# A change to a kernel

A Trainium2 kernel in raw Bass. Each change is traced through the code before it is run; then its result is given, and at the end why.

## The inputs

From the reference program:

~~~python
D_MODEL = 1024
BATCH = 1
SEQ = 1024
DEPTH = 1
N_MEM = 256
GM_GROUPS = 4
GM_DIM = 128
GM_CHUNK = 128
GM_WIDTH = GM_GROUPS * GM_DIM
DN_HEADS = 4
DN_DK = 128
DN_DV = 128
DN_CHUNK = 64
CONV_W = 4
DN_QK = DN_HEADS * DN_DK
DN_V = DN_HEADS * DN_DV
MIX_WIDTH = GM_WIDTH + DN_V
D_FF = 4 * D_MODEL
XA_HEADS = 4
XA_DIM = D_MODEL // XA_HEADS
EPS = 1e-6
IN_SIZES = (GM_WIDTH, GM_WIDTH, DN_QK, DN_QK, DN_V, DN_V, DN_HEADS, DN_HEADS)
D_IN = 2 * GM_WIDTH + 2 * DN_QK + 2 * DN_V + 2 * DN_HEADS
D_MIX = D_MODEL
W_POOL = D_MIX // 4
W_SCONV = D_MIX // 4
W_CONF = D_MIX // 4
W_ATTN = D_MIX // 4
POOL_WINDOWS = (2, 4, 8, 16)
N_POOL_GROUPS = len(POOL_WINDOWS)
POOL_GROUP = W_POOL // N_POOL_GROUPS
SCONV_K = 3
CONF_K = 31
N_HEADS = 4
HEAD_V = W_ATTN // N_HEADS
HEAD_QK = HEAD_V // 2
SPLIT_SIZES = (W_POOL, W_SCONV, W_SCONV, W_SCONV, W_CONF, W_CONF, W_ATTN, W_ATTN, W_ATTN)
D_IN_2 = sum(SPLIT_SIZES)
D_FF_2 = ((8 * D_MODEL + 3 * 256 - 1) // (3 * 256)) * 256
def setup_inputs(seed=0):
    out = dict(first_inputs(seed))
    for name, value in second_inputs(seed + 1).items():
        if name != "x":
            out[name + "_2"] = value
    return out
def setup_inputs(seed=0):
    import zlib
    import numpy as np
    out = dict(_drawn_inputs(seed))
    spreads = {}
    factors = {'gm_ln_g': 8.0,
     'gm_ln_b': 7.494,
     'gm_bs': 5.808,
     'dn_onorm': 5.759,
     'norm_xa': 8.0,
     'norm_mem': 8.0,
     'norm_ffn': 2.83,
     'conf_dw_b_2': 5.957,
     'conf_ln_g_2': 3.995,
     'conf_ln_b_2': 8.0,
     'q_norm_g_2': 8.0,
     'k_norm_g_2': 8.0,
     'lam_q1_2': 41.648,
     'lam_k1_2': 41.424,
     'lam_q2_2': 6.651,
     'lam_k2_2': 178.248,
     'subln_g_2': 3.502,
     'pool_scale_2': 2.856,
     'norm2_g_2': 3.102,
     'rel_bias_2': 2.68}
    for name, (base, spread) in spreads.items():
        noise = np.random.default_rng([zlib.crc32(name.encode()), seed]).standard_normal(out[name].shape)
        drawn = base * np.exp(spread * noise) if base else spread * noise
        out[name] = __import__('jax').numpy.asarray(drawn.astype(out[name].dtype))
    for name, factor in factors.items():
        out[name] = (out[name] * factor).astype(out[name].dtype)
    return out
~~~

## The kernel

This version passes the check below. Parts that the changes do not touch are left out, as marked.

~~~python
from contextlib import ExitStack
import numpy as np
import concourse.bass as bass
from concourse import mybir
F32 = mybir.dt.float32
F32R = mybir.dt.float32r
ALU = mybir.AluOpType
ACT = mybir.ActivationFunctionType
AX = mybir.AxisListType
P = 128
D = 1024
KT = D // P
SEQ = 1024
HALF = 512
NB = SEQ // P
MEM = 256
# ... lines 17 to 19 left out
HEADS = 4
CONV_W = 4
FF1_CHUNKS = 4096 // CB
FF2_CHUNKS = 2816 // CB
XA_D = 256
# ... lines 25 to 38 left out
N_PARAMS = _at
# ... lines 40 to 72 left out
class Count:
    def __init__(self, sem, base=0):
        self.sem, self.base = sem, base
    def at(self, n):
# ... lines 77 to 83 stand in the diff
    def counter(name, start=1):
        counters.append(Count(main.enter_context(nc.semaphore(name)), start))
        return counters[-1]
    slab_raw = sb(main, "slab_raw", [P, 2, SLAB])
    slab_hi = sb(main, "slab_hi", [P, 2, SLAB], F32R)
    slab_lo = sb(main, "slab_lo", [P, 2, SLAB], F32R)
    ident = sb(main, "ident", [P, P])
    ones = sb(main, "ones", [P, P])
    par = sb(main, "par", [P, N_PARAMS])
    eps_tile = sb(main, "eps_tile", [P, 1])
    eps_col = eps_tile[:]
    xr = sb(main, "xr", [P, KT, SEQ])
    ps = main.enter_context(nc.psum_tensor("ps", [P, 8, HALF], F32))
    def param(name):
        a, b = PARAM_COLS[name]
        return par[:, a:b]
# ... lines 100 to 105 left out
    group_done = counter("group_done")
    bank_free = counter("bank_free", 9)
    loaded = counter("loaded", 0)
    stored = counter("stored")
    sq_ready = counter("sq_ready")
    sum_done = counter("sum_done")
    log_done = counter("log_done")
    rstd_done = counter("rstd_done")
    value_done = counter("value_done")
    hi_done = counter("hi_done")
    lo_done = counter("lo_done")
    a_step = counter("a_step")
# ... lines 118 to 123 stand in the diff
    gtri_ready = pair("gtri_ready")
    rows_done = pair("rows_done")
    grams_done = pair("grams_done")
    arg_ready = pair("arg_ready")
# ... lines 128 to 144 left out
        counter(n) for n in (
            "xa_score_done", "xa_max_done", "xa_bias_done", "xa_exp_done", "xa_inv_done", "xa_p_ready", "xa_pt_done", "xa_pt_ready", "xa_o_done", "xa_o_copied"))
    (pair_loaded, d_scores, d_biased, d_max, d_exp, d_inv, d_inv2, d_scaled, d_diff, d_turned, d_copied, d_out, d_stored) = (
        counter(n) for n in (
            "pair_loaded", "d_scores", "d_biased", "d_max", "d_exp", "d_inv", "d_inv2", "d_scaled", "d_diff", "d_turned", "d_copied", "d_out", "d_stored"))
    (gate_done, up_done, down_done, gate_read, silu_done, silu_scaled, relu_done, square_done, hid_hi, hid_ready) = (
        counter(n) for n in ("gate_done", "up_done", "down_done", "gate_read", "silu_done", "silu_scaled",
                             "relu_done", "square_done", "hid_hi", "hid_ready"))
    n_slabs = slabs.shape[0]
    def load_slab(sp, g, slot, check=True):
        if check:
            sp.wait_ge(slab_split.sem, g - 1)
        sp.dma_start(slab_raw[:, slot, :], slabs[bass.ds(g, 1)].rearrange("o p n -> p (o n)"))\
          .then_inc(slab_loaded[slot].sem, 16)
    def split_hi(act, g, g_half, slot):
        act.wait_ge(slab_loaded[slot].sem, 16 * g_half + 16)
        act.activation(slab_hi[:, slot, :], slab_raw[:, slot, :], ACT.Copy).then_inc(slab_hi_done.sem, 1)
    def split_lo(pool, g, slot):
        pool.wait_ge(slab_hi_done.sem, g + 1)
        pool.tensor_tensor(slab_lo[:, slot, :], slab_raw[:, slot, :], slab_hi[:, slot, :].bitcast(F32),
                           ALU.subtract).then_inc(slab_split.sem, 1)
# ... lines 166 to 171 stand in the diff
        def _(sp):
            sp.dma_start(ident[:], const("ident")).then_inc(loaded.sem, 16)
            sp.dma_start(par[:], params).then_inc(loaded.sem, 16)
            for k in range(KT):
                sp.dma_start(xr[:, k, :], x_t[:, k, :]).then_inc(loaded.sem, 16)
            for g in range(4):
                load_slab(sp, g, g % 2, check=g >= 2)
            sp.wait_ge(loaded.sem, 16 * (2 + KT))
        @block.scalar
        def _(act):
            for g in range(2):
                split_hi(act, g, 0, g)
        @block.gpsimd
        def _(pool):
            pool.memset(ones[:], 1.0)
            pool.memset(eps_tile[:], EPS)
            for g in range(2):
                split_lo(pool, g, g)
        @block.tensor
        def _(pe):
            for c, start in starts:
                if start:
                    pe.sem_inc(c.sem, start)
    loaded.advance(16 * (2 + KT))
    class Feed:
        def __init__(self, dst, src, gain=None, norm=None, tokens=SEQ):
# ... lines 198 to 201 left out
        def act_split(self, act):
            for k in range(KT):
                act.activation(self.dst[0][:, k, :], self.src[k], ACT.Copy,
                               scale=1.0 if self.gain is None else self.gain[:, k:k + 1]).then_inc(hi_done.sem, 1)
# ... lines 206 to 212 left out
        def act_root(self, act):
            rstd, rcol = self.norm["rstd"], self.norm["rcol"]
            for hf in range(self.n_half):
                act.wait_ge(sum_done.sem, sum_done.at(hf + 1))
                act.activation(rstd[:, hf * self.w:(hf + 1) * self.w], ps[:, 6 + hf, 0:self.w], ACT.Ln,
                               scale=1.0 / D, bias=eps_col).then_inc(log_done.sem, 1)
# ... lines 219 to 245 left out
        def dve_wait_root(self, dve):
            if self.norm:
                dve.wait_ge(rstd_done.sem, rstd_done.at(1 if self.norm["rcol"] is None else 2))
        def pe_sums(self, pe):
            total = self.norm["sum"]
            pe.wait_ge(value_done.sem, value_done.at(KT - 1))
            for hf in range(self.n_half):
                pe.matmul(ps[:, 6 + hf, 0:self.w], ones[:], total[:, hf * self.w:(hf + 1) * self.w],
                          start=True, stop=True).then_inc(sum_done.sem, 1)
            if self.norm["rcol"] is not None:
                for t in range(self.tokens // P):
                    mm = pe.matmul(ps[:, 5, t:t + 1], total[:, t * P:(t + 1) * P], ones[:, 0:1], start=True, stop=True)
                mm.then_inc(sum_done.sem, 1)
        def pe_wait_sums_read(self, pe):
            if self.norm:
                pe.wait_ge(log_done.sem, log_done.at(self.parts))
# ... lines 262 to 274 left out
        def advance(self):
            if self.dst:
                hi_done.advance(KT)
                lo_done.advance(KT)
            if self.norm:
                sq_ready.advance(KT)
                value_done.advance(KT - 1)
                sum_done.advance(self.parts)
# ... lines 283 to 289 stand in the diff
        plan = []
        at, done = first_slab, 0
        for seg in segments:
            token_major = seg.get("token_major", False)
            w = CB if token_major else min(tokens, HALF)
            groups = [(t, None) for t in range(tokens // P)] if token_major else \
                     [(m, h) for m in range(2) for h in range(tokens // w)]
# ... lines 297 to 310 stand in the diff
                            for parity in range(2):
                                step(eng, p, it * 2 + (head + parity), it + head // 2, parity)
                    if (n - head) % 2:
                        step(eng, p, n - 1, (n - 1) // 2, (n - 1) % 2)
            return run
        def slot_of(p, parity):
            return (p["base"] + parity) % 2
        def bank(p, parity, j):
            return (p["done"] + parity * len(p["groups"]) + j) % depth
# ... lines 320 to 330 left out
        def act_step(act, p, s, pair, parity):
# ... lines 332 to 336 left out
            if p.get("func"):
                for j in range(G):
                    act.wait_ge(bank_free.sem, bank_free.at(count(p, s, j)))
# ... lines 340 to 343 left out
        def dve_step(dve, p, s, pair, parity):
            if is_first(p, s):
                feed.dve_split(dve)
                feed.dve_wait_root(dve)
            if p.get("wait") and (not isinstance(s, int) or s == 0) and parity == 0:
                p["wait"](dve)
            for j, (a, h) in enumerate(p["groups"]):
# ... lines 351 to 358 left out
                ins.then_inc(bank_free.sem, 1)
        def pool_step(pool, p, s, pair, parity):
            split_lo(pool, s + (p["base"] + 2), slot_of(p, parity))
        def pe_step(pe, p, s, pair, parity):
            slot, w = slot_of(p, parity), p["w"]
            pe.wait_ge(slab_split.sem, s + (p["base"] + 1))
# ... lines 365 to 370 left out
            for j, (a, h) in enumerate(p["groups"]):
                if feed and p is plan[0] and isinstance(s, int) and s == 1 and j == 1:
                    feed.pe_wait_sums_read(pe)
                pe.wait_ge(bank_free.sem, bank_free.at(count(p, s, j) - depth))
                o = ps[:, bank(p, parity, j), 0:w]
                for i, (wp, ap) in enumerate(PASSES):
                    for k in range(KT):
                        flags = dict(start=(i == 0 and k == 0), stop=(i == 2 and k == KT - 1))
                        if p["token_major"]:
                            mm = pe.matmul(o, act_in[ap][:, k, a * P:(a + 1) * P],
                                           slab_of(wp, slot)[:, k * CB:(k + 1) * CB], **flags)
                        else:
                            mm = pe.matmul(o, slab_of(wp, slot)[:, k * CB + a * P:k * CB + (a + 1) * P],
                                           act_in[ap][:, k, h * w:(h + 1) * w], **flags)
                mm.then_inc(group_done.sem, 1)
        with nc.Block() as block:
            @block.sync
            def _(sp):
# ... lines 389 to 403 stand in the diff
        with nc.Block() as block:
            @block.gpsimd
            def _(pool):
                for n, u in enumerate(units):
                    if n >= 2:
                        pool.wait_ge(p_step.sem, p_step.at(n - 1))
                    pool.tensor_tensor(sq[n % 2], u["src"], u["src"], ALU.mult).then_inc(g_step.sem, 1)
            @block.tensor
            def _(pe):
                for n, u in enumerate(units):
                    pe.wait_ge(g_step.sem, g_step.at(n + 1))
                    if n >= 2:
                        pe.wait_ge(log_done.sem, log_done.at(n - 1))
                    pe.matmul(ps[:, n % 2, :], block_ones, sq[n % 2], start=True, stop=True)\
                      .then_inc(p_step.sem, 1)
            @block.scalar
            def _(act):
                for n, u in enumerate(units):
                    act.wait_ge(p_step.sem, p_step.at(n + 1))
                    if n >= 2:
                        act.wait_ge(v_step.sem, v_step.at(n - 1))
                    act.activation(root[n % 2], ps[:, n % 2, :], ACT.Sqrt if wide else ACT.Ln, scale=u["scale"],
                                   bias=eps_col).then_inc(log_done.sem, 1)
                    if wide:
                        continue
                    act.wait_ge(log_done.sem, log_done.at(n + 1))
                    act.activation(root[n % 2], root[n % 2], ACT.Exp, scale=-0.5).then_inc(rstd_done.sem, 1)
            @block.vector
            def _(dve):
                for n, u in enumerate(units):
                    if wide:
                        dve.wait_ge(log_done.sem, log_done.at(n + 1))
                        dve.reciprocal(root[n % 2], root[n % 2]).then_inc(rstd_done.sem, 1)
                    dve.wait_ge(rstd_done.sem, rstd_done.at(n + 1))
# ... lines 438 to 447 left out
    def conv(z, n_tiles, weight, taps, tmp, func, bias=None):
        with nc.Block() as block:
            @block.scalar
            def _(act):
                for i in range(n_tiles // 2):
                    for b in range(2):
                        t = i * 2 + b
                        act.wait_ge(a_step.sem, a_step.at(i * 4))
                        act.activation(tmp[:, b], z[:, t], ACT.Copy,
                                       scale=weight[:, (t + 1) * taps - 1:(t + 1) * taps]).then_inc(a_step.sem, 1)
                    for b in range(2):
                        t = i * 2 + b
                        act.wait_ge(v_step.sem, v_step.at(i * 2 * (taps - 1) + (b + 1) * (taps - 1)))
                        act.activation(z[:, t], tmp[:, b], func,
                                       bias=0.0 if bias is None else bias[:, t:t + 1]).then_inc(a_step.sem, 1)
# ... lines 463 to 480 left out
    qk = xr
    vv = mix[:, 0:4]
    gate = mix[:, 4:8]
    ya = mix[:, 8:12]
    small = mix[:, 12]
    h_stack = main.enter_context(ExitStack())
# ... lines 487 to 489 left out
    rstd = sb(h_stack, "h1_rstd", [P, SEQ])
    rcol = sb(h_stack, "h1_rcol", [P, NB])
    x_tiles = [xr[:, k] for k in range(KT)]
    gv = mix[:, 0:4].rearrange("p a n -> p (a n)").rearrange("p (t c) -> p t c", t=NB)
    dense(h, [dict(n=2, dst=ya, func=ACT.Gelu_apprx_tanh),
              dict(n=2, dst=gv, token_major=True, func=ACT.Gelu_apprx_tanh)],
          feed=Feed(h, x_tiles, param("norm_mix"),
# ... lines 497 to 505 left out
    with nc.Block() as block:
        gsum, gmean, gvar, grstd = (gstat[:, 32 * n:32 * n + 32] for n in range(4))
        @block.sync
        def _(sp):
            sp.dma_start(wT, gm_ws_t).then_inc(loaded.sem, 16)
            sp.dma_start(tri_s, const("tri")).then_inc(loaded.sem, 16)
            sp.dma_start(rows[0:1, 0:1024], row_params).then_inc(loaded.sem, 16)
            sp.wait_ge(loaded.sem, loaded.at(48))
        @block.vector
        def _(dve):
# ... lines 516 to 536 left out
            for t in range(NB):
                dve.wait_ge(p_step.sem, p_step.at(3 + t))
# ... lines 539 to 547 left out
        def _(act):
            act.wait_ge(v_step.sem, v_step.at(3))
            act.activation(gsq, gvn, ACT.Square).then_inc(a_step.sem, 1)
            act.wait_ge(v_step.sem, v_step.at(6))
            act.activation(grstd, gvar, ACT.Sqrt).then_inc(a_step.sem, 1)
        @block.tensor
        def _(pe):
            pe.wait_ge(v_step.sem, v_step.at(4))
            pe.matmul(ps[0:1, 0, 0:512], ones[:, 0:1], wT, start=True, stop=True).then_inc(p_step.sem, 1)
# ... lines 557 to 563 left out
            mm.then_inc(p_step.sem, 1)
            for t in range(NB):
# ... lines 566 to 568 left out
                    mm = pe.matmul(ps[:, 2 + t % 4, g * P:(g + 1) * P], gv[:, t, g * P:(g + 1) * P],
                                   wT[:, g * P:(g + 1) * P], start=True, stop=True)
                mm.then_inc(p_step.sem, 1)
    loaded.advance(48)
# ... lines 573 to 618 stand in the diff
    strict = sb(st, "strict", [P, P])
    levels = sb(st, "levels", [P, 7, P])
    state = sb(st, "state", [P, W])
    resid = sb(st, "resid", [P, W])
# ... lines 623 to 645 left out
        def _(sp):
            sp.dma_start(tri[:], const("tri")).then_inc(loaded.sem, 16)
            sp.dma_start(strict[:], const("strict")).then_inc(loaded.sem, 16)
            sp.dma_start(levels[:].rearrange("p l n -> p (l n)"), const("levels")).then_inc(loaded.sem, 16)
            sp.wait_ge(loaded.sem, loaded.at(48))
# ... lines 651 to 691 left out
        def _(pe):
            pe.wait_ge(v_step.sem, v_step.at(3))
            pe.wait_ge(loaded.sem, loaded.at(48))
            pe.matmul(ps[:, 0, 0:32], tri[:], g_log, start=True, stop=True)
            pe.matmul(ps[:, 1, 0:32], ones[:], g_log, start=True, stop=True).then_inc(p_step.sem, 1)
# ... lines 697 to 710 left out
    with nc.Block() as block:
# ... lines 712 to 767 left out
        def _(act):
            with act.Fori(0, n_it) as it:
# ... lines 770 to 774 left out
                for s in range(2):
                    act.wait_ge(turned[s].sem, turned[s].at(it * 2 + 1))
                    for h in range(HEADS):
                        last = act.activation(k_dec[s][:, hs(h)], ps[:, 3 * s, hs(h)], ACT.Copy,
                                              scale=scal(kd, it, s, h))
# ... lines 780 to 896 left out
        def _(sp):
            with sp.Fori(0, n_it) as it:
                for s in range(2):
                    sp.wait_ge(o_ready.sem, o_ready.at(it * 2))
                    sp.wait_ge(state_ready.sem, state_ready.at(it * 2))
                    sp.dma_start(heads(k_cur[s][:]), qk[:, 4:8, bass.ds(it * 256 + s * P, P)])\
                      .then_inc(block_loaded[s].sem, 16)
# ... lines 904 to 915 stand in the diff
            for k in range(KT):
                sp.dma_start(xr[:, k, :], src[:, k, :]).then_inc(loaded.sem, 16)
        def wait(dve):
            dve.wait_ge(loaded.sem, loaded.at(16 * KT))
        return start, wait
    start, wait = reload_x(x_t)
    dense(y, [dict(n=4, dst=xr, add=True, wait=wait)], before=start,
          feed=Feed(y, [(ya if t < 4 else qk)[:, t % 4] for t in range(KT)]))
# ... lines 924 to 929 stand in the diff
    q_t = sb(xa, "xa_q", [P, KT, SEQ])
    k_t = sb(xa, "xa_k", [P, KT, MEM])
    v_m = sb(xa, "xa_v", [P, 2, D])
    mem = scope()
    mem_x = sb(mem, "mem_x", [P, KT, MEM])
    m = (sb(mem, "mem_hi", [P, KT, MEM], F32R), sb(mem, "mem_lo", [P, KT, MEM], F32R))
    with nc.Block() as block:
        @block.sync
        def _(sp):
            sp.dma_start(mem_x[:], mem_t).then_inc(loaded.sem, 16)
            sp.wait_ge(loaded.sem, loaded.at(16))
# ... lines 941 to 943 left out
    dense(m, [dict(n=4, dst=k_t), dict(n=4, dst=v_m, token_major=True)], tokens=MEM,
          feed=Feed(m, [mem_x[:, k] for k in range(KT)], param("norm_mem"),
                    dict(squares=q_t[:, 6:8, 0:MEM], sum=q_t[:, 5, 0:MEM], rstd=mem_rstd[:], rcol=mem_rcol[:]),
                    tokens=MEM))
    mem.close()
    h_stack = scope()
    h = (sb(h_stack, "h2_hi", [P, KT, SEQ], F32R), sb(h_stack, "h2_lo", [P, KT, SEQ], F32R))
    rstd = sb(h_stack, "h2_rstd", [P, SEQ])
    dense(h, [dict(n=4, dst=q_t)],
          feed=Feed(h, x_tiles, param("norm_xa"),
                    dict(squares=q_t[:, 6:8], sum=q_t[:, 5], rstd=rstd[:], rcol=None)))
    h_stack.close()
    at = scope()
# ... lines 957 to 962 left out
    scale = XA_D ** -0.5
    with nc.Block() as block:
        @block.sync
        def _(sp):
            with sp.Fori(0, 2) as it:
                for s in range(2):
                    sp.wait_ge(xa_o_copied.sem, xa_o_copied.at(it * 8))
                    sp.dma_start(q_h[:, s], q_t[:, bass.ds(it * 4 + s * 2, 2), :]).then_inc(xa_head_loaded[s].sem, 16)
                    sp.dma_start(k_h[:, s], k_t[:, bass.ds(it * 4 + s * 2, 2), :]).then_inc(xa_head_loaded[s].sem, 16)
                    sp.dma_start(v_h[:, s], v_m[:, :, bass.ds(it * 512 + s * 256, 256)])\
                      .then_inc(xa_head_loaded[s].sem, 16)
# ... lines 974 to 1042 left out
        def _(act):
            with act.Fori(0, 2) as it:
                for s in range(2):
# ... lines 1046 to 1053 left out
                    for u in range(8):
# ... lines 1055 to 1057 left out
                        act.wait_ge(xa_pt_done.sem, xa_pt_done.at(n + 1))
                        if u % 4 == 0:
                            act.wait_ge(xa_o_done.sem, xa_o_done.at(it * 8 + s * 4))
                        act.activation(prob_t[:, u // 4, :, (u % 4) * P:(u % 4 + 1) * P],
# ... lines 1062 to 1072 stand in the diff
        rstd = sb(st, name + "_rstd", [P, SEQ])
        hid = [[sb(st, f"{name}_hid{p}{c}", [P, 2, SEQ], F32R) for c in range(2)] for p in range(2)]
        val = sb(st, f"{name}_val", [P, 4, HALF])
        feed = Feed(h, x_tiles, gain, dict(squares=val[:].rearrange("p (a b) n -> p a (b n)", a=2), sum=rstd[:],
                                           rstd=rstd[:], rcol=None))
        per = 3 if gated else 2
        base = slab_at[0]
        total = per * n_chunks
        ends = base + total == n_slabs
# ... lines 1082 to 1095 left out
        def wait_group(eng, op, c, j):
            sem, n = {"gate": (gate_done, 4), "up": (up_done, 4), "down": (down_done, 16)}[op]
            eng.wait_ge(sem.sem, sem.at(c * n + j + 1))
        def hidden(part, cf, j):
            return hid[part][cf % 2][:, j // 2, halves[j % 2]]
        def act_step(act, op, c, s, cf, sf, it):
# ... lines 1102 to 1104 left out
            if op == "gate":
                for j in range(4):
                    act.wait_ge(gate_read.sem, gate_read.at(c * 4 + j + 1))
                    act.activation(val[:, j], val[:, j], ACT.Silu).then_inc(silu_done.sem, 1)
# ... lines 1109 to 1120 left out
        def dve_step(dve, op, c, s, cf, sf, it):
# ... lines 1122 to 1150 left out
        def pe_step(pe, op, c, s, cf, sf, it):
# ... lines 1152 to 1172 left out
            else:
                pe.wait_ge(hid_ready.sem, hid_ready.at(c * 4 + 4))
                if cf == 0:
                    feed.pe_wait_sums_read(pe)
                for j in range(16):
                    pe.wait_ge(bank_free.sem, bank_free.at(c * 16 + j - 3))
# ... lines 1179 to 1185 left out
        def pool_step(pool, op, c, s, cf, sf, it):
# ... lines 1187 to 1193 left out
        def sync_step(sp, op, c, s, cf, sf, it):
            if sf + base + 4 < n_slabs:
                load_slab(sp, base + 4 + s, (base + sf) % 2)
        with nc.Block() as block:
            for eng, step in ((block.scalar, act_step), (block.vector, dve_step), (block.tensor, pe_step),
                              (block.gpsimd, pool_step), (block.sync, sync_step)):
                eng(lambda x, step=step: sequence(x, step))
        feed.advance()
        for c, n in ((gate_done, 4 if gated else 0), (gate_read, 4 if gated else 0),
                     (silu_done, 4 if gated else 0), (silu_scaled, 4 if gated else 0), (up_done, 4), (down_done, 16),
                     (relu_done, 0 if gated else 4), (square_done, 4), (hid_hi, 4), (hid_ready, 4), (bank_free, 16)):
            c.advance(n * n_chunks)
# ... lines 1206 to 1211 stand in the diff
    with nc.Block() as block:
        @block.scalar
        def _(act):
            feed.act_squares(act)
            feed.act_root(act)
        @block.tensor
        def _(pe):
            feed.pe_sums(pe)
        @block.vector
        def _(dve):
            feed.dve_add_squares(dve)
            feed.dve_wait_root(dve)
            for k in range(KT):
                dve.scalar_tensor_tensor(out=xr[:, k], in0=xr[:, k], scalar=param("norm_final")[:, k:k + 1],
# ... lines 1226 to 1231 stand in the diff
    zv = mix[:, 4:6].rearrange("p a n -> p (a n)").rearrange("p (t c) -> p t c", t=NB)
    attn_out = c_g
    st = scope()
    h = (sb(st, "h5_hi", [P, KT, SEQ], F32R), sb(st, "h5_lo", [P, KT, SEQ], F32R))
    rstd = sb(st, "h5_rstd", [P, SEQ])
    rcol = sb(st, "h5_rcol", [P, NB])
    def spill(sp):
        for k in range(KT):
            sp.dma_start(x_spill[:, k, :], xr[:, k, :]).then_inc(stored.sem, 16)
    dense(h, [dict(n=2, dst=mix[:, 0:4]), dict(n=1, dst=zv, token_major=True), dict(n=2, dst=mix[:, 6:10]),
              dict(n=4, dst=xr, wait=lambda dve: dve.wait_ge(stored.sem, stored.at(16 * KT)))],
          before=spill,
          feed=Feed(h, x_tiles, param("norm1_2"),
# ... lines 1245 to 1249 left out
    tmp = sb(st, "m2_tmp", [P, 6, SEQ])
    edge = sb(st, "edge", [P, 2, 16])
    pw = sb(st, "pw", [P, 2, P])
    with nc.Block() as block:
        @block.sync
        def _(sp):
            sp.dma_start(edge[:].rearrange("p a n -> p (a n)"), const("pool_edge")).then_inc(loaded.sem, 16)
            sp.dma_start(pw[:].rearrange("p a n -> p (a n)"), pool_w).then_inc(loaded.sem, 16)
            sp.wait_ge(loaded.sem, loaded.at(32))
        @block.scalar
        def _(act):
            act.activation(c_g, c_g, ACT.Sigmoid).then_inc(a_step.sem, 1)
            for t in range(2):
                for hf in range(2):
                    act.wait_ge(p_step.sem, p_step.at(2 * t + hf + 1))
                    act.activation(xr[:, t, halves[hf]], ps[:, 2 * t + hf, :], ACT.Copy,
                                   scale=param("pool_scale")[:, t:t + 1])
        @block.gpsimd
        def _(pool):
            pool.tensor_tensor(s_c, s_c, s_h, ALU.mult)
            pool.wait_ge(a_step.sem, a_step.at(1))
            pool.tensor_tensor(c_a, c_a, c_g, ALU.mult)
        @block.vector
        def _(dve):
# ... lines 1274 to 1279 left out
            for t in range(2):
                u = xr[:, t]
                src, bufs = u, [tmp[:, 0], tmp[:, 1]]
                for d in range(4 if t else 2):
# ... lines 1284 to 1286 left out
                    src = o
# ... lines 1288 to 1295 left out
        def _(pe):
            for t in range(2):
                pe.wait_ge(v_step.sem, v_step.at(10 if t == 0 else 24))
                for hf in range(2):
                    pe.matmul(ps[:, 2 * t + hf, :], pw[:, t, :], tmp[:, 2 + t, halves[hf]], start=True, stop=True)\
                      .then_inc(p_step.sem, 1)
    loaded.advance(32)
    a_step.advance(1)
    v_step.advance(24)
# ... lines 1305 to 1310 stand in the diff
            for hf in range(2):
                for t in range(2):
                    pool.wait_ge(v_step.sem, v_step.at(4 * hf + t + 1))
                    pool.tensor_tensor(tmp[:, t, halves[hf]], c_a[:, t, halves[hf]], c_a[:, t, halves[hf]],
                                       ALU.mult).then_inc(g_step.sem, 1)
            pool.tensor_tensor(s_c, s_c, s_b, ALU.mult)
        @block.tensor
        def _(pe):
            for hf in range(2):
                for t in range(2):
                    mm = pe.matmul(ps[:, hf, :], ones[:], c_a[:, t, halves[hf]], start=(t == 0), stop=(t == 1))
                mm.then_inc(p_step.sem, 1)
            for hf in range(2):
                for t in range(2):
                    pe.wait_ge(g_step.sem, g_step.at(2 * hf + t + 1))
                    mm = pe.matmul(ps[:, 2 + hf, :], ones[:], tmp[:, t, halves[hf]], start=(t == 0), stop=(t == 1))
                mm.then_inc(p_step.sem, 1)
        @block.vector
        def _(dve):
            for hf in range(2):
                dve.wait_ge(p_step.sem, p_step.at(hf + 1))
                for t in range(2):
                    dve.scalar_tensor_tensor(out=c_a[:, t, halves[hf]], in0=ps[:, hf, :], scalar=-1.0 / 256,
                                             in1=c_a[:, t, halves[hf]], op0=ALU.mult, op1=ALU.add)\
                       .then_inc(v_step.sem, 1)
                dve.wait_ge(rstd_done.sem, rstd_done.at(hf + 1))
                for t in range(2):
                    dve.scalar_tensor_tensor(out=c_a[:, t, halves[hf]], in0=c_a[:, t, halves[hf]],
                                             scalar=param("conf_ln_g")[:, t:t + 1], in1=tmp[:, 2, halves[hf]],
                                             op0=ALU.mult, op1=ALU.mult).then_inc(v_step.sem, 1)
        @block.scalar
        def _(act):
            for hf in range(2):
                r = tmp[:, 2, halves[hf]]
                act.wait_ge(p_step.sem, p_step.at(3 + hf))
                act.activation(r, ps[:, 2 + hf, :], ACT.Ln, scale=1.0 / 256, bias=eps_col).then_inc(log_done.sem, 1)
                act.wait_ge(log_done.sem, log_done.at(hf + 1))
# ... lines 1348 to 1360 left out
    tmp = sb(st, "at_tmp", [P, 2, SEQ])
# ... lines 1362 to 1365 left out
    bias = sb(st, "bias", [P, HEADS, 256])
# ... lines 1367 to 1372 left out
        def _(sp):
            for dst, name in ((causal, "causal"), (hot, "onehot"), (ones32, "ones32"), (ones64, "ones64")):
                sp.dma_start(dst[:], const(name)).then_inc(loaded.sem, 16)
            sp.wait_ge(v_step.sem, v_step.at(3))
            sp.dma_start(bias_skew.rearrange("h p n -> p h n"), table[:]).then_inc(stored.sem, 16)
            sp.wait_ge(stored.sem, stored.at(16))
            for hd in range(HEADS):
                skewed = bias_skew[hd].rearrange("p n -> (p n)")[127:127 + P * 399]\
                    .rearrange("(p n) -> p n", n=399)[:, 0:256]
                sp.dma_start(bias[:, hd, :], skewed).then_inc(loaded.sem, 16)
            sp.wait_ge(loaded.sem, loaded.at(16 * 8))
# ... lines 1384 to 1411 left out
        def _(act):
            act.wait_ge(v_step.sem, v_step.at(5))
            act.activation(lam[:, 66:68], lam[:, 64:66], ACT.Exp).then_inc(a_step.sem, 1)
        @block.tensor
        def _(pe):
            pe.wait_ge(loaded.sem, loaded.at(64))
            pe.wait_ge(v_step.sem, v_step.at(2))
            for hd in range(HEADS):
                pe.matmul(ps[:, hd, 0:384], rel[0:32, hd, :], hot[0:32, :], start=True, stop=True)\
                  .then_inc(p_step.sem, 1)
# ... lines 1422 to 1427 left out
    norm_units([dict(src=z[:, t, c], out=z[:, t, c], scale=1.0 / QK2, gain=g)
                for z, g in ((zq, q_gain), (zk, param("k_norm"))) for t in range(2) for c in halves],
               ones32[:], tmp)
# ... lines 1431 to 1442 left out
    with nc.Block() as block:
        @block.sync
        def _(sp):
            with sp.Fori(0, 2) as it:
                sp.wait_ge(d_stored.sem, d_stored.at(it * NU))
                for dst, src in ((q_p[:], zq[:, bass.ds(it, 1), :].rearrange("p o n -> p (o n)")),
                                 (k_p[:], zk[:, bass.ds(it, 1), :].rearrange("p o n -> p (o n)")),
                                 (v_p[:], zv[:, :, bass.ds(it * P, P)]),
                                 (bias_p[:], bias[:, bass.ds(it * 2, 2), :])):
                    sp.dma_start(dst, src).then_inc(pair_loaded.sem, 16)
# ... lines 1453 to 1537 left out
        def _(act):
            with act.Fori(0, 2) as it:
# ... lines 1540 to 1549 left out
                for u, (hd, qb) in enumerate(units):
# ... lines 1551 to 1553 left out
                    for a in range(0, qb + 1, 4):
# ... lines 1555 to 1557 left out
                        act.activation(a_t[:, u % 2, a:b, :].rearrange("p a n -> p (a n)"),
                                       ps[:, 4 + n % 2, 0:(b - a) * P], ACT.Copy).then_inc(d_copied.sem, 1)
    norm_units([dict(src=attn_out[:, t, c], out=attn_out[:, t, c], scale=1.0 / HV2, gain=o_gain)
                for t in range(2) for c in halves], ones64[:], tmp, wide=True)
    st.close()
    y_stack = scope()
    y = (sb(y_stack, "y3_hi", [P, KT, SEQ], F32R), sb(y_stack, "y3_lo", [P, KT, SEQ], F32R))
    parts = [xr[:, 0], xr[:, 1], s_c[:, 0], s_c[:, 1], c_a[:, 0], c_a[:, 1], attn_out[:, 0], attn_out[:, 1]]
    start, wait = reload_x(x_spill)
    dense(y, [dict(n=4, dst=xr, add=True, wait=wait)], before=start, feed=Feed(y, parts))
# ... lines 1568 to 1573 stand in the diff
        def _(sp):
            for k in range(KT):
                sp.dma_start(out_t[:, k, :], xr[:, k, :]).then_inc(stored.sem, 16)
            sp.wait_ge(stored.sem, stored.at(16 * KT))
# ... lines 1578 to 1583 left out
def lay_out(a):
# ... lines 1585 to 1588 left out
    slabs = ups(m["w_in"], 0, 3072)
# ... lines 1590 to 1596 left out
    pool, s_b, s_c, s_h, c_a, c_g, zq, zk, zv = ups(m["w_in_2"])
    slabs += [zq, zk, zv, c_a, c_g, pool, s_b, s_c, s_h] + ups(m["w_out_2"])
    gate, up = ups(m["w_gate_2"]), ups(m["w_up_2"])
# ... lines 1600 to 1604 left out
    params = np.zeros((P, N_PARAMS), np.float32)
# ... lines 1606 to 1608 left out
    for name, src in (("norm_mix", "norm_mix"), ("norm_xa", "norm_xa"), ("norm_mem", "norm_mem"),
                      ("norm_ffn", "norm_ffn"), ("norm_final", "norm_final"), ("norm1_2", "norm1_g_2"),
                      ("norm2_2", "norm2_g_2")):
# ... lines 1612 to 1630 left out
    pool_w = np.zeros((P, 2, P), np.float32)
# ... lines 1632 to 1644 left out
def kernel(**inputs):
# ... lines 1646 to 1650 left out
    out_t = nc.dram_tensor("out_0_dram", (P, KT, SEQ), F32, kind="ExternalOutput").ap()
    x_spill = nc.dram_tensor("x_spill", (P, KT, SEQ), F32, kind="Internal").ap()
    bias_skew = nc.dram_tensor("bias_skew", (HEADS, P, 400), F32, kind="Internal").ap()
# ... lines 1654 to 1657 left out
~~~

## The check

Each version is built for the chip and then run in the instruction-level simulator with its race detector on. The run must end, and the outputs must be finite and agree with the reference within bounds. A version can fail by a data race, a semaphore race, a deadlock, NaN or inf, wrong values, a read of memory that it has not written, or a refusal by the build. The simulator fills memory that was never written with NaN and refuses most reads of bytes that still belong to an earlier tile.

## Change 1, to the kernel above

~~~diff
--- before.py
+++ after.py
@@ -77,7 +77,8 @@
         return self.base + n
     def advance(self, n):
         self.base += n
-def build(nc, main, x_t, mem_t, slabs, params, row_params, gm_ws_t, pool_w, consts, x_spill, bias_skew, out_t):
+def build(nc, main, x_t, mem_t, slabs, params, row_params, gm_ws_t, pool_w, consts, x_spill, bias_skew, out_t,
+          stop=99, dump=None):
     def sb(stack, name, shape, dt=F32):
         return stack.enter_context(nc.sbuf_tensor(name, shape, dt))
     counters = []
@@ -118,6 +119,9 @@
     v_step = counter("v_step")
     g_step = counter("g_step")
     p_step = counter("p_step")
+    conv_started = counter("conv_started")
+    tap_done = counter("tap_done")
+    conv_done = counter("conv_done")
     def pair(name):
         return [counter(f"{name}{s}") for s in range(2)]
     block_loaded = pair("block_loaded")
@@ -166,6 +170,7 @@
     PASSES = ((0, 0), (0, 1), (1, 0))
     def slab_of(part, slot):
         return (slab_hi, slab_lo)[part][:, slot, :]
+    halves = [slice(0, HALF), slice(HALF, SEQ)]
     starts = [(c, c.base) for c in counters]
     with nc.Block() as block:
         @block.sync
@@ -283,7 +288,7 @@
                 log_done.advance(self.parts)
                 rstd_done.advance(1 if self.norm["rcol"] is None else 2)
     slab_at = [0]
-    def dense(act_in, segments, feed=None, rstd=None, tokens=SEQ, before=None):
+    def dense(act_in, segments, feed=None, rstd=None, tokens=SEQ, before=None, beside=None):
         if feed and feed.norm:
             rstd = (feed.norm["rstd"], feed.norm["rcol"])
         first_slab = slab_at[0]
@@ -297,14 +302,16 @@
             plan.append(dict(seg, base=at, done=done, w=w, groups=groups, token_major=token_major))
             at, done = at + seg["n"], done + seg["n"] * len(groups)
         n_all = at - first_slab
-        depth = 8 if tokens == SEQ else 4
-        def passes(step):
+        depth = 4 if tokens < SEQ or beside else 8
+        def passes(step, work=None):
             def run(eng):
                 for p in plan:
                     n = p["n"]
-                    head = min(n, 2) if p is plan[0] else 0
+                    head = n if beside else min(n, 2) if p is plan[0] else 0
                     for s in range(head):
                         step(eng, p, s, s // 2, s % 2)
+                        if work:
+                            work(eng, p["base"] - first_slab + s)
                     loops = (n - head) // 2
                     if loops:
                         with eng.Fori(0, loops) as it:
@@ -389,15 +396,22 @@
                 if before:
                     before(sp)
                 passes(sync_step)(sp)
-            block.scalar(passes(act_step))
-            block.vector(passes(dve_step))
-            block.gpsimd(passes(pool_step))
-            block.tensor(passes(pe_step))
+            work = beside or dict(act=None, dve=None, pool=None, pe=None)
+            block.scalar(passes(act_step, work["act"]))
+            block.vector(passes(dve_step, work["dve"]))
+            block.gpsimd(passes(pool_step, work["pool"]))
+            block.tensor(passes(pe_step, work["pe"]))
         group_done.advance(done)
         bank_free.advance(done)
         if feed:
             feed.advance()
         slab_at[0] += n_all
+    def dumped(ap_sbuf, ap_dram=None):
+        with nc.Block() as block:
+            @block.sync
+            def _(sp):
+                sp.dma_start(ap_dram if ap_dram is not None else dump, ap_sbuf).then_inc(stored.sem, 16)
+                sp.wait_ge(stored.sem, stored.at(16))
     def norm_units(units, block_ones, tmp, wide=False):
         sq = [tmp[:, 0, 0:HALF], tmp[:, 0, HALF:SEQ]]
         root = [tmp[:, 1, 0:HALF], tmp[:, 1, HALF:SEQ]]
@@ -573,46 +587,110 @@
     v_step.advance(10 + 2 * NB)
     a_step.advance(2)
     p_step.advance(2 + NB)
-    dense(h, [dict(n=4, dst=qk), dict(n=2, dst=vv), dict(n=2, dst=gate, func=ACT.Silu)], rstd=(rstd, rcol))
+    if stop == 2:
+        return dumped(ya, dump[:, 0:4, :])
+    temp = [gate[:, 0:2], gate[:, 2:4]]
+    wl_hi = sb(h_stack, "wl_hi", [P, 64], F32R)
+    wl_lo = sb(h_stack, "wl_lo", [P, 64], F32R)
     logits = small[:, 0:64]
-    wl_stack = main.enter_context(ExitStack())
-    wl_hi = sb(wl_stack, "wl_hi", [P, 64], F32R)
-    wl_lo = sb(wl_stack, "wl_lo", [P, 64], F32R)
-    with nc.Block() as block:
-        @block.scalar
-        def _(act):
+    N_PAIRS, N_NORMED, TAPS = 6, 4, 2 * (CONV_W - 1)
+    def tile_of(t):
+        return qk[:, t] if t < 8 else vv[:, t - 8]
+    def act_beside(act, s):
+        if s == 0:
             act.activation(wl_hi[:], param("w_logits"), ACT.Copy).then_inc(a_step.sem, 1)
-        @block.vector
-        def _(dve):
+        if s < N_PAIRS:
+            act.wait_ge(bank_free.sem, bank_free.at(4 * s + 4))
+            if s >= 2:
+                act.wait_ge(v_step.sem, v_step.at(2 * (s - 2) + 3))
+            for b in range(2):
+                t = 2 * s + b
+                act.activation(temp[s % 2][:, b], tile_of(t), ACT.Copy,
+                               scale=param("dn_conv")[:, (t + 1) * CONV_W - 1:(t + 1) * CONV_W])\
+                   .then_inc(conv_started.sem, 1)
+        n = s - 1
+        if 0 <= n < N_NORMED:
+            root = temp[n % 2]
+            for u in range(4):
+                act.wait_ge(sum_done.sem, sum_done.at(4 * n + u + 1))
+                act.activation(root[:, u // 2, halves[u % 2]], ps[:, 4 + u, :], ACT.Ln, bias=eps_col)\
+                   .then_inc(log_done.sem, 1)
+            act.wait_ge(log_done.sem, log_done.at(4 * n + 4))
+            act.activation(root, root, ACT.Exp, scale=-0.5).then_inc(rstd_done.sem, 1)
+        if s < N_PAIRS:
+            for b in range(2):
+                act.wait_ge(tap_done.sem, tap_done.at(TAPS * s + TAPS - 1 + b))
+                act.activation(tile_of(2 * s + b), temp[s % 2][:, b], ACT.Silu).then_inc(conv_done.sem, 1)
+    def dve_beside(dve, s):
+        if s == 0:
             dve.wait_ge(a_step.sem, a_step.at(1))
             dve.tensor_tensor(wl_lo[:], param("w_logits"), wl_hi[:].bitcast(F32), ALU.subtract)\
                .then_inc(v_step.sem, 1)
-            dve.wait_ge(p_step.sem, p_step.at(1))
-            dve.tensor_tensor(logits.rearrange("p (t c) -> p t c", t=NB),
-                              ps[:, 0, 0:64].rearrange("p (t c) -> p t c", t=NB),
-                              rcol[:].unsqueeze(2).to_broadcast([P, NB, 8]), ALU.mult)
-        @block.tensor
-        def _(pe):
+        if s < N_PAIRS:
+            for back in range(1, CONV_W):
+                for b in range(2):
+                    t = 2 * s + b
+                    if back == 1:
+                        dve.wait_ge(conv_started.sem, conv_started.at(2 * s + b + 1))
+                    else:
+                        dve.wait_ge(tap_done.sem, tap_done.at(TAPS * s + 2 * (back - 2) + b + 1))
+                    dve.scalar_tensor_tensor(
+                        out=temp[s % 2][:, b, back:SEQ], in0=tile_of(t)[:, 0:SEQ - back],
+                        scalar=param("dn_conv")[:, (t + 1) * CONV_W - 1 - back:(t + 1) * CONV_W - back],
+                        in1=temp[s % 2][:, b, back:SEQ], op0=ALU.mult, op1=ALU.add).then_inc(tap_done.sem, 1)
+        n = s - 1
+        if 0 <= n < N_NORMED:
+            dve.wait_ge(rstd_done.sem, rstd_done.at(n + 1))
+            for b in range(2):
+                t = 2 * n + b
+                dve.scalar_tensor_tensor(out=qk[:, t], in0=qk[:, t], scalar=128.0 ** -0.5 if t < 4 else 1.0,
+                                         in1=temp[n % 2][:, b], op0=ALU.mult, op1=ALU.mult).then_inc(v_step.sem, 1)
+        if s == 7:
+            for hf in range(2):
+                dve.wait_ge(p_step.sem, p_step.at(hf + 1))
+                r = rstd[0:8, halves[hf]]
+                dve.tensor_tensor(r, ps[0:8, 4 + hf, :], r, ALU.mult).then_inc(v_step.sem, 1)
+            dve.wait_ge(p_step.sem, p_step.at(3))
+            dve.tensor_copy(logits, ps[:, 6, 0:64])
+    def pool_beside(pool, s):
+        if s < N_NORMED:
+            for b in range(2):
+                pool.wait_ge(conv_done.sem, conv_done.at(2 * s + b + 1))
+                pool.tensor_tensor(temp[s % 2][:, b], qk[:, 2 * s + b], qk[:, 2 * s + b], ALU.mult)\
+                    .then_inc(g_step.sem, 1)
+    def pe_beside(pe, s):
+        n = s - 1
+        if 0 <= n < N_NORMED:
+            pe.wait_ge(log_done.sem, log_done.at(4 * n))
+            for u in range(4):
+                pe.wait_ge(g_step.sem, g_step.at(2 * n + u // 2 + 1))
+                pe.matmul(ps[:, 4 + u, :], ones[:], temp[n % 2][:, u // 2, halves[u % 2]], start=True, stop=True)\
+                  .then_inc(sum_done.sem, 1)
+        if s == 7:
+            pe.wait_ge(log_done.sem, log_done.at(4 * N_NORMED))
             pe.wait_ge(v_step.sem, v_step.at(1))
+            for hf in range(2):
+                for i, (wp, ap) in enumerate(PASSES):
+                    for k in range(KT):
+                        mm = pe.matmul(ps[0:8, 4 + hf, :], (wl_hi, wl_lo)[wp][:, k * 8:k * 8 + 8],
+                                       h[ap][:, k, halves[hf]],
+                                       start=(i == 0 and k == 0), stop=(i == 2 and k == KT - 1))
+                mm.then_inc(p_step.sem, 1)
+            pe.wait_ge(v_step.sem, v_step.at(2 * N_NORMED + 3))
             for t in range(NB):
-                for i, (wp, ap) in enumerate(((0, 0), (0, 1), (1, 0))):
-                    for k in range(KT):
-                        mm = pe.matmul(ps[:, 0, t * 8:t * 8 + 8], h[ap][:, k, t * P:(t + 1) * P],
-                                       (wl_hi, wl_lo)[wp][:, k * 8:k * 8 + 8],
-                                       start=(i == 0 and k == 0), stop=(i == 2 and k == KT - 1))
+                mm = pe.transpose(ps[:, 6, t * 8:t * 8 + 8], rstd[0:8, t * P:(t + 1) * P], ident[0:8, 0:8])
             mm.then_inc(p_step.sem, 1)
-    a_step.advance(1)
-    v_step.advance(1)
-    p_step.advance(1)
-    wl_stack.close()
+    dense(h, [dict(n=4, dst=qk), dict(n=2, dst=vv),
+              dict(n=2, dst=gate, func=ACT.Silu,
+                   wait=lambda dve: dve.wait_ge(conv_done.sem, conv_done.at(2 * N_PAIRS)))],
+          rstd=(rstd, rcol), beside=dict(act=act_beside, dve=dve_beside, pool=pool_beside, pe=pe_beside))
+    for c, n in ((a_step, 1), (v_step, 2 * N_NORMED + 3), (g_step, 2 * N_NORMED), (p_step, 3),
+                 (conv_started, 2 * N_PAIRS), (tap_done, TAPS * N_PAIRS), (conv_done, 2 * N_PAIRS),
+                 (sum_done, 4 * N_NORMED), (log_done, 4 * N_NORMED), (rstd_done, N_NORMED)):
+        c.advance(n)
     h_stack.close()
-    t_stack = main.enter_context(ExitStack())
-    tmp = sb(t_stack, "conv_tmp", [P, 4, SEQ])
-    conv(qk, 8, param("dn_conv"), CONV_W, tmp[:, 0:2], ACT.Silu)
-    conv(vv, 4, param("dn_conv")[:, 32:48], CONV_W, tmp[:, 0:2], ACT.Silu)
-    norm_units([dict(src=z, out=z, scale=1.0, gain=128.0 ** -0.5 if t < 4 else 1.0)
-                for t in range(8) for z in (qk[:, t, 0:HALF], qk[:, t, HALF:SEQ])], ones[:], tmp)
-    t_stack.close()
+    if stop == 4:
+        return dumped(qk[:])
     st = main.enter_context(ExitStack())
     W = HEADS * P
     tri = sb(st, "tri", [P, P])
@@ -904,12 +982,13 @@
                     sp.dma_start(heads(v_cur[s][:]), vv[:, 0:4, bass.ds(it * 256 + s * P, P)])\
                       .then_inc(block_loaded[s].sem, 16)
     st.close()
+    if stop == 5:
+        return dumped(qk[:])
     norm_units([dict(src=z[:, hf * HALF:(hf + 1) * HALF], out=z[:, hf * HALF:(hf + 1) * HALF], scale=1.0 / 128,
                      gain=param("dn_onorm"), times=gate[:, t, hf * HALF:(hf + 1) * HALF])
                 for t in range(HEADS) for z in [qk[:, t]] for hf in range(2)], ones[:], vv[:, 0:2])
     y_stack = main.enter_context(ExitStack())
     y = (sb(y_stack, "y1_hi", [P, KT, SEQ], F32R), sb(y_stack, "y1_lo", [P, KT, SEQ], F32R))
-    halves = [slice(0, HALF), slice(HALF, SEQ)]
     def reload_x(src):
         def start(sp):
             sp.wait_ge(lo_done.sem, lo_done.at(KT))
@@ -924,6 +1003,8 @@
     loaded.advance(16 * KT)
     y_stack.close()
     mix_stack.close()
+    if stop == 6:
+        return dumped(xr[:])
     def scope():
         return main.enter_context(ExitStack())
     xa = scope()
@@ -1062,11 +1143,15 @@
                                        ps[:, 2 + u % 2, 0:MEM].rearrange("p (t n) -> p t n", t=2), ACT.Copy)\
                            .then_inc(xa_pt_ready.sem, 1)
     at.close()
+    if stop == 7:
+        return dumped(q_t[:])
     y_stack = scope()
     y = (sb(y_stack, "y2_hi", [P, KT, SEQ], F32R), sb(y_stack, "y2_lo", [P, KT, SEQ], F32R))
     dense(y, [dict(n=4, dst=xr, add=True)], feed=Feed(y, [q_t[:, t] for t in range(KT)]))
     y_stack.close()
     xa.close()
+    if stop == 8:
+        return dumped(xr[:])
     def mlp(gain, n_chunks, gated, name):
         st = scope()
         h = (sb(st, name + "_hi", [P, KT, SEQ], F32R), sb(st, name + "_lo", [P, KT, SEQ], F32R))
@@ -1206,6 +1291,8 @@
         slab_at[0] += total
         st.close()
     mlp(param("norm_ffn"), FF1_CHUNKS, False, "ff1")
+    if stop == 9:
+        return dumped(xr[:])
     st = scope()
     final = sb(st, "final", [P, 4, SEQ])
     feed = Feed(None, x_tiles, None, dict(squares=final[:, 0:2], sum=final[:, 2], rstd=final[:, 3], rcol=None))
@@ -1226,6 +1313,8 @@
                                          in1=final[:, 3], op0=ALU.mult, op1=ALU.mult)
     feed.advance()
     st.close()
+    if stop == 10:
+        return dumped(xr[:])
     m2 = scope()
     mix = sb(m2, "mix2", [P, 13, SEQ])
     zq, zk, c_a, c_g = mix[:, 0:2], mix[:, 2:4], mix[:, 6:8], mix[:, 8:10]
@@ -1305,6 +1394,8 @@
     p_step.advance(4)
     conv(s_c, 2, param("sconv_w"), 3, tmp[:, 0:2], ACT.Copy)
     conv(c_a, 2, param("conf_dw_w"), CONF_K, tmp[:, 0:2], ACT.Identity, bias=param("conf_dw_b"))
+    if stop == 11:
+        return dumped(c_a, dump[:, 0:2, :])
     with nc.Block() as block:
         @block.gpsimd
         def _(pool):
@@ -1568,6 +1659,8 @@
     loaded.advance(16 * KT)
     y_stack.close()
     m2.close()
+    if stop == 13:
+        return dumped(xr[:])
     mlp(param("norm2_2"), FF2_CHUNKS, True, "ff2")
     with nc.Block() as block:
         @block.sync
~~~

### Trace

1. Hunks in order.
 - `build` gains `stop=99, dump=None`.
 - Three counters are new: `conv_started`, `tap_done`, `conv_done`. `halves` is defined earlier.
 - `dense` takes `beside`. Depth becomes 4, every trip is unrolled, and `work(eng, slab)` runs after each step on ACT, DVE, Pool and PE.
 - `dumped` and the `if stop == n` returns are added.
 - The logits block, two `conv` calls and one `norm_units` call are removed. `act_beside`, `dve_beside`, `pool_beside` and `pe_beside` replace them, using `temp` (the two halves of `gate`), PSUM banks 4 to 7, `rstd[0:8]` and `logits`.
 - Ten counters are advanced.

2. Stubs. With `stop=99` no `if stop == ...` is true, so `dump[:, 0:4, :]` is never evaluated on None. The new parameters stand last with defaults, so the caller's argument list still fits. The three counters are created before `starts = [(c, c.base) for c in counters]`, so they receive their start value.

3. Unrolling. `head = n if beside`, so `loops` is 0 and `(n - head) % 2` is 0. The calls are `step(eng, p, s, s // 2, s % 2)`. The Fori form passed `it * 2 + parity, it, parity` for later segments, which gives the same numbers. The slab index given to `work` is `p["base"] - first_slab + s`: 0..3 for qk, 4..5 for vv, 6..7 for gate. Integer `s` already occurred in the first segment of every dense. The bodies of `act_step` and `sync_step` are partly left out.

4. Banks. Each slab has 4 groups and depth is 4, so `bank` gives j = 0..3. PE waits `bank_free.at(count - depth)`, the release of the same bank one slab earlier. The beside work writes `ps[:, 4 + u, :]` and bank 6 only. Nothing is shared.

5. Convolution, s=0. ACT waits `bank_free.at(4 * s + 4)` = 4, so DVE has written tiles 0 and 1. It copies the scaled tile into `temp[0]`, with `conv_started` going to 1 then 2.
 - DVE back=1 waits 1, then 2. back=2 waits `tap_done` 1, 2. back=3 waits 3, 4. Six increments result.
 - ACT's Silu waits `6 * s + 5 + b`: 5 for b=0, 6 for b=1, which are exactly the back=3 taps. Silu overwrites the tile only after every tap has read it.
 - At s=5 the waits are 35 and 36, and the tiles are 10 and 11, that is vv 2 and 3. Weight columns reach `(11+1)*4` = 48, matching the old `[:, 32:48]` for vv.

6. Norm for n = s-1, traced at s=1, n=0. Pool waits `conv_done` 1 and 2, then squares into `temp[0]`, which Silu has finished reading. PE waits `log_done.at(0)` and `g_step` 1, 1, 2, 2, and writes banks 4..7. ACT waits `sum_done` 1..4, and Ln overwrites the square slice that PE has just read. ACT then waits `log_done` 4 before Exp. DVE waits `rstd_done` 1 and scales qk. The chain reaches back through PE and Pool to `conv_done`, so qk's Silu write and Pool's read are both ordered before DVE's write. At n=3 PE waits `log_done` 12, so the banks have been read. Scale 1.0, bias eps and gain `128.0 ** -0.5` for t < 4 match the removed call.

7. Is `temp` reused too early? At s=2 ACT waits `v_step.at(3)`: one for `wl_lo` plus two for n=0. At s=4 it waits 7 (n=2 finished), and at s=5 it waits 9 (n=3 finished). Those increments come from `dve_beside(s - 1)`. The taps at s use the other half from the norm of s-1.

8. Gate lands on `temp`. `dve_step` at slab 6 has s=0 and parity 0 in its segment, so `p["wait"]` fires: `conv_done.at(12)`. That is ACT's last Silu at slab 5. The last norm use, n=3 on `temp[1]`, precedes it through `v_step` 9. Slab 7 follows on DVE. The overwrite is covered.

9. Deadlock. Could DVE at s stall ACT at s?
 - DVE does its taps before waiting for `rstd_done`. ACT's copies come before its wait on `sum_done`. `sum_done` needs Pool at s-1, which needs ACT's Silu at s-1, already earlier in ACT's queue.
 - Pool at s waits for Silu at s only after `pool_step(s)` has split slab s+2. PE's step s+1 needs slab s+1 split, done in `pool_step(s - 1)`.
 - At slab 6 ACT's in-place Silu needs DVE, which needs `act_beside(5)`, earlier on ACT.
 No cycle appears.

10. Logits, s=7. `wl_hi` waits for nothing; `wl_lo` waits `a_step` 1; PE waits `v_step` 1 and `log_done` 16, so banks 4 and 5 are free. The matmul has stationary [128, 8] and moving [128, 512], giving `ps[0:8, 4 + hf, :]`: 512 fp32, one bank. `k * 8` slices match the former layout.
 - DVE waits `p_step` 1 and 2, reads PSUM with one SBUF operand, and writes `rstd[0:8]`. `rstd` comes from a matmul against `ones`, so every partition holds the token's value: the product is right.
 - PE waits `v_step.at(11)` = 1+8+2 and transposes [8, 128] into [128, 8] at `t * 8`, in bank 6, whose last Ln is inside `log_done` 16. DVE copies after `p_step` 3. The result is token-major with 8 columns per t, as before.

11. Does writing `rstd[0:8]` race with the dense evacuation that reads `rstd`? Those reads are `dve_step` instructions, earlier on the same DVE queue. PE's wait before `p_step` does not cover slab 7's `bank_free`, so only queue order separates them. The Trainium skill's VectorE page calls that queue strict FIFO, and the hazard it measures is a later read of a tail not yet written. Here an earlier read precedes a later write, with a long run of 24 matmuls between. No other engine touches `rstd` before the `v_step` wait. This is the thinnest order found, yet it holds on the datapath.

12. Advances. `a_step` 1, `v_step` 11, `g_step` 8, `p_step` 3, `conv_started` 12, `tap_done` 36, `conv_done` 12, `sum_done` 16, `log_done` 16, `rstd_done` 4. Each equals the increments counted above, and each counter has one incrementing engine in this block. So no semaphore race follows.

13. Space. `wl_hi` and `wl_lo` keep their 256 bytes each, and were also allocated with `h_stack` open before; `conv_tmp` is gone. `logits` is written in full before the next block. `halves` and `logits` keep their meaning for later readers.

14. Weighing. No fault was found. The riskiest new accesses are the gate evacuation over `temp`, closed by `conv_done.at(2 * N_PAIRS)`, and the in-place `rstd[0:8]` product, closed only by DVE order. The remaining doubt lies in the left-out step bodies and in how the detector treats same-queue write-after-read. The forecast is a pass.

Verdict before the run: it passes the check (chance of passing: 82 in 100).

### Result

The version failed with a data race.

~~~text
RaceCondition: Single-core race (core 0)
WRITE(h1_rstd) without proper synchronization with prior op READ(h1_rstd) which is DVE instruction #165, but this WRITE is only synchronized with DVE instructions through #162.
Prior Instruction I-1541 : DVE TensorTensor wait:S[group_done]>=56 out=[dt.float32@mix_set+7168:[[13312, 128], [1, 512]]] in=[dt.float32@ps_set+1024:[[4096, 128], [1, 512]], dt.float32@h1_rstd_set:[[1024, 128], [1, 512]]] op=AluOpType.mult  update:S[bank_free]++1
Current Instruction I-1545 : DVE TensorTensor wait:S[p_step]>=12 out=[dt.float32@h1_rstd_set:[[1024, 8], [1, 512]]] in=[dt.float32@ps_set+2048:[[4096, 8], [1, 512]], dt.float32@h1_rstd_set:[[1024, 8], [1, 512]]] op=AluOpType.mult  update:S[v_step]++1
~~~

## Trying a fix

Step 11 found this pair: I-1545 writes `h1_rstd` after I-1541 on DVE read it, ordered by queue alone, and the detector rejects that (#165 against #162). DVE must wait for its own 32 `bank_free` increments before the first product; one wait covers both halves.

~~~diff
--- before.py
+++ after.py
@@ -647,4 +647,5 @@
                                          in1=temp[n % 2][:, b], op0=ALU.mult, op1=ALU.mult).then_inc(v_step.sem, 1)
         if s == 7:
+            dve.wait_ge(bank_free.sem, bank_free.at(32))
             for hf in range(2):
                 dve.wait_ge(p_step.sem, p_step.at(hf + 1))
~~~

Eight slabs of four groups give 32 increments, all from evacuations issued earlier on DVE, so the wait covers every read of `rstd` in this dense. PE runs slab 7 before `pe_beside(7)`, so no cycle arises. `bank_free` advances only after the block, so the count is right. The remaining risk is a fault hidden behind this one, in the transposes, the copy to `logits` or the left-out later code; it looks small. Chance of passing: 88 in 100.

The patched version passed the check.

The pass confirms that the added wait supplies the order that the detector wanted. The patched version was not run on a chip. It cures the fault and keeps the whole change; the first product needed only 31 of the 32 increments, not all 32 as the forecast says, since the j=3 evacuation reads the other half of `rstd`; the second product needs the 32nd. The forecast's "covers every read of `rstd` in this dense" is too wide: the products and PE's transposes read it later. No other printed place needs mending.

## Why change 1 failed

By the message, a read that is earlier on the DVE queue is not ordered before a later write by queue order alone. Before the change the logits were scaled by `rcol`, and neither this dense nor the logits block wrote `rstd`.

Chip harm is unclear: the stale same-engine accesses that the VectorE page measures are reads after writes, whereas this is a write after a read, and the j=3 evacuation and 24 matmuls intervene.

The trace in hindsight. Step 11 went wrong. It found the exact place and wrote that PE's wait "does not cover slab 7's `bank_free`, so only queue order separates them", then closed it with "yet it holds on the datapath". That took issue order for completion order.

It also credited strict FIFO to the VectorE page; the TensorE and PSUM pages say it, about queues. Same-engine waits are often required, because the pipelines are deep.

The printed code showed the expected discipline: the taps wait on `tap_done`, which DVE itself increments, before the next DVE tap. The product into `r` had no such wait on `bank_free`. PE's last group waits only for 32 - 4 = 28 releases, which leaves four evacuations uncovered; the patched version waits for all 32.

Step 14 repeated the error by calling the product "closed only by DVE order" and forecasting a pass. The counts in steps 10 and 12 hold on recount.

To carry over. When a change makes an engine's compute instruction overwrite a buffer that its own earlier compute instructions in the same Block read, find a wait or an explicit drain covering the last of those reads; under this race detector, queue order alone does not count.
